# A change to a kernel

A Trainium2 kernel in Tile for eight cores. Each change is traced through the code before it is run; then its result is given, and at the end why.

## The inputs

From the reference program:

~~~python
D_MODEL = 1024
BATCH = 1
SEQ = 1024
DEPTH = 1
N_MIXERS = 2
N_HGRN_LAYERS = (DEPTH + N_MIXERS - 1) // N_MIXERS
N_ATTN_LAYERS = (DEPTH - 1 + N_MIXERS - 1) // N_MIXERS
HGRN_HEAD_DIM = 128
HGRN_HEADS = D_MODEL // HGRN_HEAD_DIM
HGRN_CHUNK = 64
ATTN_HEADS = 16
ATTN_HEAD_DIM = D_MODEL // ATTN_HEADS
DILATED_GROUPS = ((128, 1), (512, 4), (2048, 16))
N_GROUPS = len(DILATED_GROUPS)
ATTN_BLOCK = 128
MLP_HIDDEN = 4 * D_MODEL
NORM_EPS = 1e-6
kernel_name = "hybrid_hgrn2_dilated_attn_trunk"
_drawn_inputs = setup_float32
def setup_float32(seed: int = 0) -> dict:
    key = jax.random.key(0)
    ks = jax.random.split(key, 13)
    nrm = lambda k, shape: jax.random.normal(k, shape, jnp.float32)
    d = D_MODEL
    return {
        "x": nrm(ks[0], (BATCH, SEQ, d)),
        "norm_mix": 1.0 + 0.02 * nrm(ks[1], (DEPTH, d)),
        "norm_mlp": 1.0 + 0.02 * nrm(ks[2], (DEPTH, d)),
        "norm_final": 1.0 + 0.02 * nrm(ks[3], (d,)),
        "hgrn_w_in": nrm(ks[4], (N_HGRN_LAYERS, d, 4 * d)) * d ** -0.5,
        "hgrn_lower_bound": 0.5 * nrm(ks[5], (N_HGRN_LAYERS, d)),
        "hgrn_out_norm": 1.0 + 0.02 * nrm(ks[6], (N_HGRN_LAYERS, d)),
        "hgrn_w_out": nrm(ks[7], (N_HGRN_LAYERS, d, d)) * d ** -0.5,
        "attn_w_qkv": nrm(ks[8], (N_ATTN_LAYERS, d, N_GROUPS * 3 * d)) * d ** -0.5,
        "attn_w_out": nrm(ks[9], (N_ATTN_LAYERS, d, d)) * d ** -0.5,
        "mlp_w1": nrm(ks[10], (DEPTH, d, MLP_HIDDEN)) * d ** -0.5,
        "mlp_w2": nrm(ks[11], (DEPTH, MLP_HIDDEN, d)) * MLP_HIDDEN ** -0.5,
    }
def setup_float32(seed=0):
    import zlib
    import numpy as np
    out = dict(_drawn_inputs(seed))
    spreads = {}
    factors = {'norm_mix': 3.256, 'norm_mlp': 10.342, 'norm_final': 9.034, 'hgrn_out_norm': 4.951}
    for name, (base, spread) in spreads.items():
        noise = np.random.default_rng([zlib.crc32(name.encode()), seed]).standard_normal(out[name].shape)
        drawn = base * np.exp(spread * noise) if base else spread * noise
        out[name] = __import__('jax').numpy.asarray(drawn.astype(out[name].dtype))
    for name, factor in factors.items():
        out[name] = (out[name] * factor).astype(out[name].dtype)
    return out
def setup_inputs():
    return {k: jnp.asarray(v).astype(jnp.bfloat16) for k, v in setup_float32(0).items()}
~~~

## The kernel

This version passes the check below.

~~~python
import numpy as np
import ml_dtypes
import concourse.bass as bass
import concourse.tile as tile
from concourse import mybir
F32 = mybir.dt.float32
BF16 = mybir.dt.bfloat16
U8 = mybir.dt.uint8
ACT = mybir.ActivationFunctionType
ALU = mybir.AluOpType
GROUPS = [list(range(8))]
EPS = 1e-6
D = 1024
NL = 6
PE = mybir.EngineType.PE
SP = mybir.EngineType.SP
def input_shard_spec():
    return {}
def _consts():
    ident = np.eye(128, dtype=np.float32).astype(ml_dtypes.bfloat16)
    m = np.zeros((128, NL, 32), dtype=np.uint8)
    s = np.arange(32)[:, None]
    t = np.arange(32)[None, :]
    one = np.zeros((NL, 32, 32), dtype=np.uint8)
    one[0] = s == t
    for l in range(5):
        one[l + 1] = ((s >> (l + 1)) == (t >> (l + 1))) & (((t >> l) & 1) == 1) & (((s >> l) & 1) == 0)
    for j in range(4):
        m[32 * j:32 * j + 32] = one.transpose(1, 0, 2)
    return ident, m
def kernel(tc: tile.TileContext, ins: dict, outs: list) -> None:
    nc = tc.nc
    x = ins["x"]
    w_in = ins["hgrn_w_in"]
    w_out = ins["hgrn_w_out"]
    w1 = ins["mlp_w1"]
    w2 = ins["mlp_w2"]
    out = outs[0]
    SYNC = mybir.DependencyInfo(mybir.DependencyClass.Sync, mybir.DependencyReason.DATA)
    ident_np, mask_np = _consts()
    ident_d = nc.inline_tensor(ident_np, name="ident_c")
    mask_d = nc.inline_tensor(mask_np.reshape(128, NL * 32), name="mask_c")
    W2A = 12
    with tc.sbuf_pool(name="wts", bufs=1) as wts, tc.sbuf_pool(name="keep", bufs=1) as keep, \
            tc.psum_pool(name="ps", bufs=1) as ps, tc.manual_schedule():
        w1_sb = wts.tile([128, 8, 4096], BF16, name="w1_sb")
        w2_sb = wts.tile([128, W2A, 1024], BF16, name="w2_sb")
        wo_sb = wts.tile([128, 8, 1024], BF16, name="wo_sb")
        ident = keep.tile([128, 128], BF16, name="ident")
        masks = keep.tile([128, NL, 32], U8, name="masks")
        g_mix = keep.tile([128, 8], BF16, name="g_mix")
        g_mixf = keep.tile([128, 8], F32, name="g_mixf")
        g_mlp = keep.tile([128, 8], BF16, name="g_mlp")
        g_on = keep.tile([128, 8], BF16, name="g_on")
        g_fin = keep.tile([128, 1024], BF16, name="g_fin")
        nhalf = keep.tile([128, 8], F32, name="nhalf")
        rstd = keep.tile([128, 8], F32, name="rstd")
        ss = keep.tile([128, 8], F32, name="ss")
        st = keep.tile([128, 8], F32, name="st")
        og = [keep.tile([128, 4, 128], BF16, name=f"og{h}") for h in range(2)]
        ogx = [keep.tile([128, 4, 128], BF16, name=f"ogx{h}") for h in range(2)]
        xown = keep.tile([128, 1024], BF16, name="xown")
        xoT = keep.tile([128, 8, 128], BF16, name="xoT")
        x1T = keep.tile([128, 8, 128], BF16, name="x1T")
        x1g = keep.tile([128, 8, 128], BF16, name="x1g")
        a = keep.tile([128, 32, 128], BF16, name="a")
        fall = keep.tile([128, 8, 1024], BF16, name="fall")
        zeros = keep.tile([128, 512], BF16, name="zeros")
        nc.vector.memset(zeros[:], 0.0)
        nc.scalar.preload_act_table(ACT.Sigmoid)
        nc.vector.memset(nhalf[:], -0.5)
        nc.scalar.dma_start(out=ident[:], in_=ident_d[:, :])
        chain = []
        def load(eng, o, i, depth=None):
            ins_ = eng.dma_start(out=o, in_=i)
            if depth is not None and len(chain) >= depth:
                tc.add_manual_dep(ins_.ins, chain[-depth].name, SYNC)
            chain.append(ins_.ins)
        with tc.collective(replica_groups=GROUPS, shared_outs=[ogx[0][:], ogx[1][:]], sems=2) as cc:
            with tc.sbuf_pool(name="ph1", bufs=1) as ph1, tc.sbuf_pool(name="hp", bufs=2) as hp:
                win_sb = ph1.tile([128, 8, 4, 128], BF16, name="win_sb")
                xT = ph1.tile([128, 8, 1024], BF16, name="xT")
                xts = [fall[:, c, :] for c in range(8)]
                V = ph1.tile([128, 8, 128], BF16, name="V")
                gs = ph1.tile([128, 8, 128], BF16, name="gs")
                S32 = ph1.tile([128, 128], F32, name="S32")
                def load_w(j):
                    load(nc.sync, win_sb[:, :, j, :],
                         w_in[0, :, bass.ds(pid * 128 + j * 1024, 128)].rearrange("(k p) n -> p k n", p=128))
                for c in range(4):
                    load(nc.sync, xts[c], x[0, c * 128:(c + 1) * 128, :])
                pid = nc.sync.partition_id()
                load_w(1)
                with nc.allow_non_contiguous_dma(reason="small gains"):
                    load(nc.sync, g_mix[:], ins["norm_mix"][0, :].rearrange("(k p) -> p k", p=128))
                load_w(0)
                for c in range(4, 8):
                    load(nc.sync, xts[c], x[0, c * 128:(c + 1) * 128, :])
                load(nc.sync, masks[:].rearrange("p a b -> p (a b)"), mask_d[:, :])
                load_w(2)
                load_w(3)
                load(nc.sync, xown[:], x[0].rearrange("(c r p) d -> c r p d", c=8, r=8)[:, bass.ds(pid, 1), :, :])
                with nc.allow_non_contiguous_dma(reason="small gains"):
                    load(nc.sync, g_on[:], ins["hgrn_out_norm"][0, :].rearrange("(k p) -> p k", p=128))
                    load(nc.sync, g_mlp[:], ins["norm_mlp"][0, :].rearrange("(k p) -> p k", p=128))
                for i in range(4):
                    load(nc.sync, wo_sb[:, 2 * i:2 * i + 2, :],
                         w_out[0, i * 256:(i + 1) * 256, :].rearrange("(h p) n -> p h n", p=128), 3)
                for i in range(16):
                    load(nc.sync, w1_sb[:, :, i * 256:(i + 1) * 256],
                         w1[0, :, i * 256:(i + 1) * 256].rearrange("(k p) n -> p k n", p=128), 3)
                load(nc.sync, g_fin[:], ins["norm_final"][:].unsqueeze(0).to_broadcast([128, 1024]))
                for i in range(W2A // 2):
                    load(nc.sync, w2_sb[:, 2 * i:2 * i + 2, :],
                         w2[0, i * 256:(i + 1) * 256, :].rearrange("(m p) n -> p m n", p=128), 3)
                def scale_w(j, eng, k0=0, k1=8):
                    eng.tensor_tensor(out=win_sb[:, k0:k1, j, :], in0=win_sb[:, k0:k1, j, :],
                                      in1=g_mix[:, k0:k1].unsqueeze(2).to_broadcast([128, k1 - k0, 128]), op=ALU.mult)
                def warm(n):
                    wps = ps.tile([128, 512], F32, name="ig", bufs=2)
                    for _ in range(n):
                        nc.tensor.matmul(wps[:], zeros[:, 0:128], zeros[:], start=True, stop=True)
                def sq(c, eng):
                    junk = ph1.tile([128, 1024], BF16, name="junk", bufs=1)
                    if eng == "act":
                        nc.scalar.activation(out=junk[:], in_=xts[c], func=ACT.Square, accum_out=ss[:, c:c + 1])
                    else:
                        nc.vector.scalar_tensor_tensor(out=junk[:], in0=xts[c], scalar=1.0, in1=xts[c], op0=ALU.mult,
                                                       op1=ALU.mult, accum_out=ss[:, c:c + 1])
                def rs(c):
                    nc.gpsimd.tensor_scalar(out=rstd[:, c:c + 1], in0=ss[:, c:c + 1], scalar1=1.0 / D, scalar2=EPS,
                                            op0=ALU.mult, op1=ALU.add)
                    nc.gpsimd.tensor_tensor(out=rstd[:, c:c + 1], in0=rstd[:, c:c + 1], in1=nhalf[:, 0:1], op=ALU.pow)
                def sc(c):
                    nc.vector.tensor_scalar(out=xts[c], in0=xts[c], scalar1=rstd[:, c:c + 1], scalar2=None, op0=ALU.mult)
                tps = {}
                def tr(c):
                    tps[c] = ps.tile([128, 8, 128], BF16, name="tp", bufs=2)
                    for k in range(8):
                        nc.tensor.transpose(tps[c][:, k, :], fall[:, c, k * 128:(k + 1) * 128], ident[:])
                def ev(c, eng):
                    if eng == "act":
                        nc.scalar.copy(out=xT[:, :, c * 128:(c + 1) * 128], in_=tps[c][:])
                    else:
                        nc.vector.tensor_copy(out=xT[:, :, c * 128:(c + 1) * 128], in_=tps[c][:])
                class Half:
                    pass
                def start(h):
                    H = Half()
                    H.h = h
                    H.cs = slice(h * 512, (h + 1) * 512)
                    H.F = [hp.tile([128, 512 >> l], F32, name=f"F{l}") for l in range(8)]
                    H.kB = hp.tile([128, 512], BF16, name="kB")
                    H.qs = hp.tile([128, 512], BF16, name="qs")
                    H.qA = hp.tile([128, 512], BF16, name="qA")
                    H.P32 = hp.tile([128, 4, 32], BF16, name="P32")
                    H.PT = hp.tile([128, 4, 128], BF16, name="PT")
                    nc.gpsimd.memset(H.P32[:], 0.0)
                    nc.gpsimd.memset(H.PT[:], 0.0)
                    return H
                def proj_f(H, u, n=4):
                    if u == 0:
                        H.fT = ps.tile([128, 512], F32, name="qf", bufs=2)
                    for k in range(u * 8 // n, (u + 1) * 8 // n):
                        nc.tensor.matmul(H.fT[:], win_sb[:, k, 1, :], xT[:, k, H.cs], start=(k == 0), stop=(k == 7))
                    if u == n - 1:
                        nc.scalar.activation(out=H.F[0][:], in_=H.fT[:], func=ACT.Sigmoid)
                        nc.scalar.activation(out=H.kB[:], in_=H.fT[:], func=ACT.Sigmoid, scale=-1.0)
                def proj_q(H, u, n=4):
                    if u == 0:
                        H.qT = ps.tile([128, 512], F32, name="qf", bufs=2)
                    for k in range(u * 8 // n, (u + 1) * 8 // n):
                        nc.tensor.matmul(H.qT[:], win_sb[:, k, 0, :], xT[:, k, H.cs], start=(k == 0), stop=(k == 7))
                    if u == n - 1:
                        sq = ph1.tile([128, 512], F32, name="sq")
                        nc.scalar.activation(out=sq[:], in_=H.qT[:], func=ACT.Sigmoid)
                        nc.vector.scalar_tensor_tensor(out=H.qs[:], in0=H.qT[:], scalar=128.0 ** -0.5, in1=sq[:],
                                                       op0=ALU.mult, op1=ALU.mult)
                        nc.vector.tensor_tensor(out=H.qA[:], in0=H.qs[:], in1=H.F[0][:], op=ALU.mult)
                igs = {}
                def proj_ig(c, u):
                    if u == 0:
                        igs[c] = ps.tile([128, 256], F32, name="ig", bufs=2)
                    ig = igs[c]
                    for k in range(4 * u, 4 * u + 4):
                        nc.tensor.matmul(ig[:], xT[:, k, c * 128:(c + 1) * 128],
                                         win_sb[:, k, 2:4, :].rearrange("p a b -> p (a b)"),
                                         start=(k == 0), stop=(k == 7))
                    if u == 1:
                        sg = hp.tile([128, 128], F32, name="sg")
                        nc.scalar.copy(out=V[:, c, :], in_=ig[:, 0:128])
                        nc.scalar.activation(out=sg[:], in_=ig[:, 128:256], func=ACT.Sigmoid)
                        nc.vector.tensor_tensor(out=gs[:, c, :], in0=ig[:, 128:256], in1=sg[:], op=ALU.mult)
                def ftree(H, l):
                    pr = H.F[l][:].rearrange("p (n two) -> p n two", two=2)
                    nc.vector.tensor_tensor(out=H.F[l + 1][:], in0=pr[:, :, 0], in1=pr[:, :, 1], op=ALU.mult)
                def upd(H, l):
                    w = 1 << l
                    n = 512 // (2 * w)
                    qv = H.qA[:].rearrange("p (n two w) -> p n two w", two=2, w=w)
                    kv = H.kB[:].rearrange("p (n two w) -> p n two w", two=2, w=w)
                    fv = H.F[l][:].rearrange("p (n two) -> p n two", two=2)
                    f0 = fv[:, :, 0:1].to_broadcast([128, n, w])
                    f1 = fv[:, :, 1:2].to_broadcast([128, n, w])
                    nc.vector.tensor_tensor(out=qv[:, :, 1, :], in0=qv[:, :, 1, :], in1=f0, op=ALU.mult)
                    nc.gpsimd.tensor_tensor(out=kv[:, :, 0, :], in0=kv[:, :, 0, :], in1=f1, op=ALU.mult)
                def level(H, lv):
                    qA, kB, PT = H.qA, H.kB, H.PT
                    if lv <= 5:
                        qq = H.qs if lv == 0 else qA
                        S = ps.tile([128, 4, 32], F32, name="S", bufs=2)
                        for c in range(4):
                            for j in range(4):
                                o = c * 128 + 32 * j
                                nc.tensor.matmul(S[32 * j:32 * j + 32, c, :], kB[:, o:o + 32], qq[:, o:o + 32],
                                                 start=True, stop=True)
                        if lv > 0:
                            upd(H, lv - 1)
                        nc.vector.copy_predicated(H.P32[:], masks[:, lv:lv + 1, :].to_broadcast([128, 4, 32]), S[:])
                        ftree(H, lv)
                    elif lv == 6:
                        S5 = ps.tile([128, 4, 32], F32, name="S", bufs=2)
                        for c in range(4):
                            for jj in range(2):
                                o = c * 128 + 64 * jj
                                nc.tensor.matmul(S5[64 * jj:64 * jj + 32, c, :], kB[:, o:o + 32], qA[:, o + 32:o + 64],
                                                 start=True, stop=True)
                        upd(H, 5)
                        ftree(H, 6)
                        for jj in range(2):
                            nc.scalar.copy(out=PT[64 * jj:64 * jj + 32, :, 64 * jj + 32:64 * jj + 64],
                                           in_=S5[64 * jj:64 * jj + 32, :, :])
                        for j in range(4):
                            nc.vector.tensor_copy(out=PT[32 * j:32 * j + 32, :, 32 * j:32 * j + 32],
                                                  in_=H.P32[32 * j:32 * j + 32, :, :])
                    else:
                        S6 = ps.tile([128, 4, 64], F32, name="S", bufs=2)
                        for c in range(4):
                            o = c * 128
                            nc.tensor.matmul(S6[0:64, c, :], kB[:, o:o + 64], qA[:, o + 64:o + 128], start=True, stop=True)
                        upd(H, 6)
                        nc.scalar.copy(out=PT[0:64, :, 64:128], in_=S6[0:64, :, :])
                state = {"bf": None}
                def finish_a(H):
                    kt_ps = ps.tile([128, 4, 128], BF16, name="S", bufs=2)
                    for c in range(4):
                        nc.tensor.transpose(kt_ps[:, c, :], H.kB[:, c * 128:(c + 1) * 128], ident[:])
                    H.kT = hp.tile([128, 4, 128], BF16, name="kT")
                    nc.scalar.copy(out=H.kT[:], in_=kt_ps[:])
                def finish_b(H):
                    h = H.h
                    H.U = ps.tile([128, 4, 128], F32, name="S", bufs=2)
                    for c in range(4 if h == 0 else 3):
                        nc.tensor.matmul(H.U[:, c, :], H.kT[:, c, :], V[:, 4 * h + c, :], start=True, stop=True)
                    H.O = ps.tile([128, 4, 128], F32, name="S", bufs=2)
                    H.so = hp.tile([128, 4], F32, name="so")
                    H.ro = hp.tile([128, 4], F32, name="ro")
                    H.sb = [state["bf"]]
                def chain_s(H, c):
                    if H.h == 1 and c == 3:
                        return
                    if H.sb[c] is None:
                        nc.vector.tensor_copy(out=S32[:], in_=H.U[:, c, :])
                    else:
                        nc.vector.scalar_tensor_tensor(out=S32[:], in0=S32[:], scalar=H.F[7][:, c:c + 1], in1=H.U[:, c, :],
                                                       op0=ALU.mult, op1=ALU.add)
                    sbf = hp.tile([128, 128], BF16, name="sbf", bufs=4)
                    nc.vector.tensor_copy(out=sbf[:], in_=S32[:])
                    H.sb.append(sbf)
                    state["bf"] = sbf
                def out_o(H, c):
                    first = H.sb[c] is None
                    nc.tensor.matmul(H.O[:, c, :], H.PT[:, c, :], V[:, 4 * H.h + c, :], start=True, stop=first)
                    if not first:
                        nc.tensor.matmul(H.O[:, c, :], H.qA[:, c * 128:(c + 1) * 128], H.sb[c][:], start=False, stop=True)
                    junk2 = hp.tile([128, 128], BF16, name="junk2")
                    nc.scalar.activation(out=junk2[:], in_=H.O[:, c, :], func=ACT.Square, accum_out=H.so[:, c:c + 1])
                    nc.gpsimd.tensor_scalar(out=H.ro[:, c:c + 1], in0=H.so[:, c:c + 1], scalar1=1.0 / 128, scalar2=EPS,
                                            op0=ALU.mult, op1=ALU.add)
                    nc.gpsimd.tensor_tensor(out=H.ro[:, c:c + 1], in0=H.ro[:, c:c + 1], in1=nhalf[:, 0:1], op=ALU.pow)
                def out_g(H, c):
                    nc.vector.scalar_tensor_tensor(out=og[H.h][:, c, :], in0=H.O[:, c, :], scalar=H.ro[:, c:c + 1],
                                                   in1=gs[:, 4 * H.h + c, :], op0=ALU.mult, op1=ALU.mult)
                def finish_c(H):
                    out_o(H, 0)
                    chain_s(H, 0)
                    out_o(H, 1)
                    chain_s(H, 1)
                    out_g(H, 0)
                    out_o(H, 2)
                    chain_s(H, 2)
                    out_g(H, 1)
                    out_o(H, 3)
                    out_g(H, 2)
                    out_g(H, 3)
                def send(h):
                    return cc.remote_dma_broadcast_einops(
                        ogx[h][:].rearrange("p a b -> p (a b)"), og[h][:].rearrange("p a b -> p (a b)"),
                        remote_sem=cc.sems[h], rearrange="R (S p) f -> S (R p) f")
                def arrive(h, inc):
                    cc.wait_inc(cc.sems[h], inc, acquire=[ogx[h][:]])
                def own_T():
                    tpx = ps.tile([128, 8, 128], BF16, name="tp", bufs=2)
                    for k in range(8):
                        nc.tensor.transpose(tpx[:, k, :], xown[:, k * 128:(k + 1) * 128], ident[:])
                    nc.scalar.copy(out=xoT[:], in_=tpx[:])
                def mix_a(h):
                    hs = slice(64 * h, 64 * h + 64)
                    tpo = ps.tile([128, 4, 8, 16], BF16, name="tp", bufs=2)
                    for c in range(4):
                        nc.tensor.transpose(tpo[:, c, :, :].rearrange("p a b -> p (a b)"), ogx[h][:, c, :], ident[:])
                    oT = keep.tile([128, 8, 4, 16], BF16, name="oT", bufs=2)
                    nc.vector.tensor_tensor(out=oT[:], in0=tpo[:].rearrange("p c h t -> p h c t"),
                                            in1=g_on[:].unsqueeze(2).unsqueeze(3).to_broadcast([128, 8, 4, 16]), op=ALU.mult)
                    mx = ps.tile([128, 8, 64], F32, name="tp", bufs=2)
                    for d in range(8):
                        for hh in range(8):
                            nc.tensor.matmul(mx[:, d, :], wo_sb[:, hh, d * 128:(d + 1) * 128],
                                             oT[:, hh, :, :].rearrange("p a b -> p (a b)"), start=(hh == 0), stop=(hh == 7))
                        if d % 4 == 3:
                            ds = slice(d - 3, d + 1)
                            nc.vector.tensor_tensor(out=x1T[:, ds, hs], in0=mx[:, ds, :], in1=xoT[:, ds, hs], op=ALU.add)
                            nc.vector.tensor_tensor(out=x1g[:, ds, hs], in0=x1T[:, ds, hs],
                                                    in1=g_mlp[:, ds].unsqueeze(2).to_broadcast([128, 4, 64]), op=ALU.mult)
                def mlp1(h, g):
                    hs = slice(64 * h, 64 * h + 64)
                    hps = ps.tile([128, 8, 64], F32, name="qf", bufs=2)
                    for m in range(8):
                        mm = 8 * g + m
                        for k in range(8):
                            nc.tensor.matmul(hps[:, m, :], w1_sb[:, k, mm * 128:(mm + 1) * 128], x1g[:, k, hs],
                                             start=(k == 0), stop=(k == 7))
                    r = keep.tile([128, 8, 64], F32, name="r", bufs=2)
                    nc.scalar.activation(out=r[:], in_=hps[:], func=ACT.Relu)
                    nc.vector.tensor_tensor(out=a[:, 8 * g:8 * g + 8, hs], in0=r[:], in1=r[:], op=ALU.mult)
                A = start(0)
                B = start(1)
                warm(9)
                for c in range(4):
                    sq(c, "act")
                    rs(c)
                sc(0)
                tr(0)
                warm(1)
                sc(1)
                tr(1)
                warm(1)
                ev(0, "dve")
                sc(2)
                tr(2)
                warm(1)
                ev(1, "act")
                sc(3)
                tr(3)
                warm(1)
                ev(2, "dve")
                ev(3, "dve")
                scale_w(1, nc.vector)
                scale_w(0, nc.gpsimd)
                for c in (4, 5, 6):
                    sq(c, "act")
                    rs(c)
                    sc(c)
                proj_f(A, 0, 1)
                sq(7, "dve")
                rs(7)
                proj_q(A, 0, 1)
                tr(4)
                tr(5)
                ev(4, "act")
                sc(7)
                tr(6)
                ev(5, "dve")
                tr(7)
                scale_w(2, nc.gpsimd)
                level(A, 0)
                ev(6, "act")
                ev(7, "act")
                proj_f(B, 0)
                proj_f(B, 1)
                level(A, 1)
                proj_f(B, 2)
                proj_f(B, 3)
                level(A, 2)
                scale_w(3, nc.vector, 0, 4)
                proj_q(B, 0)
                proj_q(B, 1)
                level(A, 3)
                scale_w(3, nc.vector, 4, 8)
                proj_q(B, 2)
                proj_q(B, 3)
                level(A, 4)
                proj_ig(0, 0)
                proj_ig(0, 1)
                level(A, 5)
                proj_ig(1, 0)
                proj_ig(1, 1)
                level(A, 6)
                level(B, 0)
                proj_ig(2, 0)
                level(A, 7)
                proj_ig(2, 1)
                level(B, 1)
                finish_a(A)
                proj_ig(3, 0)
                proj_ig(3, 1)
                level(B, 2)
                finish_b(A)
                finish_c(A)
                chain_s(A, 3)
                inc = send(0)
                proj_ig(4, 0)
                level(B, 3)
                proj_ig(4, 1)
                level(B, 4)
                proj_ig(5, 0)
                proj_ig(5, 1)
                level(B, 5)
                proj_ig(6, 0)
                proj_ig(6, 1)
                level(B, 6)
                proj_ig(7, 0)
                proj_ig(7, 1)
                level(B, 7)
                own_T()
                finish_a(B)
                finish_b(B)
                finish_c(B)
                arrive(0, inc)
                inc = send(1)
                mix_a(0)
                for g in range(4):
                    mlp1(0, g)
                arrive(1, inc)
        with tc.sbuf_pool(name="ph2", bufs=1) as ph2:
            w2b = ph2.tile([128, 32 - W2A, 1024], BF16, name="w2b")
            for i in range((32 - W2A) // 2):
                load(nc.sync, w2b[:, 2 * i:2 * i + 2, :],
                     w2[0, (W2A + 2 * i) * 128:(W2A + 2 * i + 2) * 128, :].rearrange("(m p) n -> p m n", p=128), 3)
            mix_a(1)
            gather = tc.collective(replica_groups=GROUPS, shared_outs=[fall[:]], sems=1)
            cc = gather.__enter__()
            for g in range(4):
                mlp1(1, g)
            x1p = ps.tile([128, 1024], BF16, name="tp", bufs=2)
            for k in range(8):
                nc.tensor.transpose(x1p[:, k * 128:(k + 1) * 128], x1T[:, k, :], ident[:])
            x1 = ph2.tile([128, 1024], F32, name="x1")
            nc.scalar.copy(out=x1[:], in_=x1p[:])
            junk3 = ph2.tile([128, 1024], BF16, name="junk3")
            nc.scalar.activation(out=junk3[:], in_=x1[:], func=ACT.Square, accum_out=st[:, 0:1])
            nc.gpsimd.tensor_scalar(out=st[:, 1:2], in0=st[:, 0:1], scalar1=1.0 / D, scalar2=EPS, op0=ALU.mult, op1=ALU.add)
            nc.vector.reciprocal(out=st[:, 2:3], in_=st[:, 1:2])
            x2 = ph2.tile([128, 1024], F32, name="x2")
            fin = ph2.tile([128, 1024], BF16, name="fin")
            y = [ps.tile([128, 512], F32, name="ig", bufs=2) for n in range(2)]
            for m in range(32):
                for n in range(2):
                    sl = slice(n * 512, (n + 1) * 512)
                    nc.tensor.matmul(y[n][:], a[:, m, :], w2_sb[:, m, sl] if m < W2A else w2b[:, m - W2A, sl],
                                     start=(m == 0), stop=(m == 31))
            for n in range(2):
                sl = slice(n * 512, (n + 1) * 512)
                nc.vector.scalar_tensor_tensor(out=x2[:, sl], in0=y[n][:], scalar=st[:, 2:3], in1=x1[:, sl],
                                               op0=ALU.mult, op1=ALU.add)
                junk4 = ph2.tile([128, 512], BF16, name="junk4")
                nc.scalar.activation(out=junk4[:], in_=x2[:, sl], func=ACT.Square, accum_out=st[:, 3 + n:4 + n])
            nc.vector.tensor_tensor(out=st[:, 5:6], in0=st[:, 3:4], in1=st[:, 4:5], op=ALU.add)
            nc.gpsimd.tensor_scalar(out=st[:, 6:7], in0=st[:, 5:6], scalar1=1.0 / D, scalar2=EPS, op0=ALU.mult, op1=ALU.add)
            nc.gpsimd.tensor_tensor(out=st[:, 7:8], in0=st[:, 6:7], in1=nhalf[:, 0:1], op=ALU.pow)
            nc.vector.scalar_tensor_tensor(out=fin[:], in0=x2[:], scalar=st[:, 7:8], in1=g_fin[:], op0=ALU.mult, op1=ALU.mult)
            inc = cc.remote_dma_broadcast_einops(fall[:], fin[:], remote_sem=cc.sems[0], repeat="R p f -> S p R f")
            cc.wait_inc(cc.sems[0], inc, acquire=[fall[:]])
            gather.__exit__(None, None, None)
            ov = out[0].rearrange("(c r p) d -> r c p d", c=8, r=8)
            for r8 in range(8):
                nc.sync.dma_start(out=ov[r8], in_=fall[:, r8, :])
~~~

## The check

Each version is built for the chip and then run in the instruction-level simulator with its race detector on. The run must end, and the outputs must be finite and agree with the reference within bounds. A version can fail by a data race, a semaphore race, a deadlock, NaN or inf, wrong values, a read of memory that it has not written, or a refusal by the build. The simulator fills memory that was never written with NaN and refuses most reads of bytes that still belong to an earlier tile. Tile gives a tile its slot at its first write; tiles of one tag take their slots in the order in which the code first writes them, while other ready work may be reordered; a deadlock over slots is found when the kernel is built.

## Change 1, to the kernel above

~~~diff
--- before.py
+++ after.py
@@ -116,8 +116,8 @@
                 def scale_w(j, eng, k0=0, k1=8):
                     eng.tensor_tensor(out=win_sb[:, k0:k1, j, :], in0=win_sb[:, k0:k1, j, :],
                                       in1=g_mix[:, k0:k1].unsqueeze(2).to_broadcast([128, k1 - k0, 128]), op=ALU.mult)
-                def warm(n):
-                    wps = ps.tile([128, 512], F32, name="ig", bufs=2)
+                def warm(n, name="ig"):
+                    wps = ps.tile([128, 512], F32, name=name, bufs=2)
                     for _ in range(n):
                         nc.tensor.matmul(wps[:], zeros[:, 0:128], zeros[:], start=True, stop=True)
                 def sq(c, eng):
@@ -249,10 +249,10 @@
                     nc.scalar.copy(out=H.kT[:], in_=kt_ps[:])
                 def finish_b(H):
                     h = H.h
-                    H.U = ps.tile([128, 4, 128], F32, name="S", bufs=2)
+                    H.U = ps.tile([128, 4, 128], F32, name="qf", bufs=2)
                     for c in range(4 if h == 0 else 3):
                         nc.tensor.matmul(H.U[:, c, :], H.kT[:, c, :], V[:, 4 * h + c, :], start=True, stop=True)
-                    H.O = ps.tile([128, 4, 128], F32, name="S", bufs=2)
+                    H.O = ps.tile([128, 4, 128], F32, name="ig", bufs=2)
                     H.so = hp.tile([128, 4], F32, name="so")
                     H.ro = hp.tile([128, 4], F32, name="ro")
                     H.sb = [state["bf"]]
@@ -275,24 +275,26 @@
                         nc.tensor.matmul(H.O[:, c, :], H.qA[:, c * 128:(c + 1) * 128], H.sb[c][:], start=False, stop=True)
                     junk2 = hp.tile([128, 128], BF16, name="junk2")
                     nc.scalar.activation(out=junk2[:], in_=H.O[:, c, :], func=ACT.Square, accum_out=H.so[:, c:c + 1])
-                    nc.gpsimd.tensor_scalar(out=H.ro[:, c:c + 1], in0=H.so[:, c:c + 1], scalar1=1.0 / 128, scalar2=EPS,
+                def out_r(H, c):
+                    nc.gpsimd.tensor_scalar(out=H.ro[:, c:c + 2], in0=H.so[:, c:c + 2], scalar1=1.0 / 128, scalar2=EPS,
                                             op0=ALU.mult, op1=ALU.add)
-                    nc.gpsimd.tensor_tensor(out=H.ro[:, c:c + 1], in0=H.ro[:, c:c + 1], in1=nhalf[:, 0:1], op=ALU.pow)
+                    nc.gpsimd.tensor_tensor(out=H.ro[:, c:c + 2], in0=H.ro[:, c:c + 2], in1=nhalf[:, 0:2], op=ALU.pow)
                 def out_g(H, c):
                     nc.vector.scalar_tensor_tensor(out=og[H.h][:, c, :], in0=H.O[:, c, :], scalar=H.ro[:, c:c + 1],
                                                    in1=gs[:, 4 * H.h + c, :], op0=ALU.mult, op1=ALU.mult)
-                def finish_c(H):
+                def finish_c(H, between=lambda i: None):
                     out_o(H, 0)
                     chain_s(H, 0)
                     out_o(H, 1)
                     chain_s(H, 1)
-                    out_g(H, 0)
+                    out_r(H, 0)
                     out_o(H, 2)
                     chain_s(H, 2)
-                    out_g(H, 1)
+                    between(0)
                     out_o(H, 3)
-                    out_g(H, 2)
-                    out_g(H, 3)
+                    out_r(H, 2)
+                    for c in range(4):
+                        out_g(H, c)
                 def send(h):
                     return cc.remote_dma_broadcast_einops(
                         ogx[h][:].rearrange("p a b -> p (a b)"), og[h][:].rearrange("p a b -> p (a b)"),
@@ -355,78 +357,83 @@
                 warm(1)
                 ev(2, "dve")
                 ev(3, "dve")
-                scale_w(1, nc.vector)
-                scale_w(0, nc.gpsimd)
+                scale_w(1, nc.gpsimd)
+                scale_w(0, nc.vector)
                 for c in (4, 5, 6):
                     sq(c, "act")
                     rs(c)
                     sc(c)
                 proj_f(A, 0, 1)
-                sq(7, "dve")
+                proj_q(A, 0, 1)
+                sq(7, "act")
                 rs(7)
-                proj_q(A, 0, 1)
                 tr(4)
                 tr(5)
+                scale_w(2, nc.gpsimd)
+                level(A, 0)
                 ev(4, "act")
                 sc(7)
+                ev(5, "dve")
                 tr(6)
-                ev(5, "dve")
+                ev(6, "act")
+                level(A, 1)
                 tr(7)
-                scale_w(2, nc.gpsimd)
-                level(A, 0)
-                ev(6, "act")
-                ev(7, "act")
+                ev(7, "dve")
+                level(A, 2)
+                scale_w(3, nc.vector, 0, 4)
                 proj_f(B, 0)
                 proj_f(B, 1)
-                level(A, 1)
+                level(A, 3)
+                scale_w(3, nc.vector, 4, 8)
                 proj_f(B, 2)
                 proj_f(B, 3)
-                level(A, 2)
-                scale_w(3, nc.vector, 0, 4)
+                level(A, 4)
+                proj_ig(0, 0)
                 proj_q(B, 0)
                 proj_q(B, 1)
-                level(A, 3)
-                scale_w(3, nc.vector, 4, 8)
+                level(A, 5)
                 proj_q(B, 2)
                 proj_q(B, 3)
-                level(A, 4)
-                proj_ig(0, 0)
                 proj_ig(0, 1)
-                level(A, 5)
+                level(A, 6)
                 proj_ig(1, 0)
                 proj_ig(1, 1)
-                level(A, 6)
-                level(B, 0)
+                level(A, 7)
                 proj_ig(2, 0)
-                level(A, 7)
                 proj_ig(2, 1)
-                level(B, 1)
                 finish_a(A)
                 proj_ig(3, 0)
                 proj_ig(3, 1)
+                level(B, 0)
+                finish_b(A)
+                finish_c(A, lambda i: level(B, 1))
+                inc = send(0)
+                chain_s(A, 3)
                 level(B, 2)
-                finish_b(A)
-                finish_c(A)
-                chain_s(A, 3)
-                inc = send(0)
+                warm(2, "tp")
                 proj_ig(4, 0)
                 level(B, 3)
+                warm(2, "tp")
                 proj_ig(4, 1)
                 level(B, 4)
+                warm(2, "tp")
                 proj_ig(5, 0)
                 proj_ig(5, 1)
                 level(B, 5)
+                warm(2, "tp")
                 proj_ig(6, 0)
                 proj_ig(6, 1)
                 level(B, 6)
+                warm(2, "tp")
                 proj_ig(7, 0)
                 proj_ig(7, 1)
                 level(B, 7)
+                warm(2, "tp")
                 own_T()
                 finish_a(B)
                 finish_b(B)
+                arrive(0, inc)
                 finish_c(B)
-                arrive(0, inc)
                 inc = send(1)
                 mix_a(0)
                 for g in range(4):
~~~

### Trace

1. The diff, hunk by hunk.
- `warm(n, name="ig")`: the tag is now a parameter; the tile stays [128, 512] F32, 2 KiB, one bank.
- `finish_b`: `H.U` moves from tag S to qf, `H.O` from S to ig. Both are [128, 4, 128] F32, one bank.
- `out_o` loses its two gpsimd instructions; `out_r(H, c)` does them on columns c:c+2 of `H.so`, `H.ro` and `nhalf`.
- `finish_c`: `out_r(0)` follows `out_o(1)`, `between(0)` precedes `out_o(3)`, and all four `out_g` come last.
- Schedule: `scale_w(1)` and `scale_w(0)` swap engines; `proj_q(A)` precedes `sq(7)`, now on ACT; `tr(6)`, `tr(7)` and their evacuations interleave with levels 0 to 2 of A; B's projections move later; `level(B, 0)` and `level(B, 1)` move into A's finish; `chain_s(A, 3)` follows `send(0)`; six `warm(2, "tp")` are added; `arrive(0, inc)` precedes `finish_c(B)`.

2. PSUM space. Tags ig, tp, qf and S have two buffers each: eight slots. tp holds [128, 8, 128] BF16 = 2048 bytes, and the warm tile is 512 × 4 = 2048 bytes. No slot grows past a bank, and the total is the eight banks the Trainium skill gives per partition.

3. Tag qf by hand. First writes run fT(A) slot 0, qT(A) slot 1, fT(B) slot 0, qT(B) slot 1, U(A) slot 0, U(B) slot 1, then the `hps` tiles. Can U(A) meet a live fT(B)? The readers of fT(B) are two ACT sigmoids emitted at `proj_f(B, 3)`, long before `finish_b(A)`. U(B) follows qT(B), whose last reader is the DVE multiply producing `H.qs`. The last reader of U(A) is `chain_s(A, 3)`, emitted before `finish_b(B)` and before any `mlp1`. No release lies behind its own waiter.

4. Tag ig. After the opening warm tiles come ig0, ig1, ig2, ig3, O(A), ig4, ig5, ig6, ig7, O(B), y0, y1. O(A) takes ig2's place; its readers (`V` copy, sigmoid, `gs` multiply) come with `proj_ig(2, 1)`. Then ig4 follows ig3, finished before `finish_b(A)`. ig5 follows O(A), last read by `out_g(A, 3)`, which precedes `send(0)`. O(B) follows ig6, y0 follows ig7, y1 follows O(B); all are read earlier in text. ig0 stays open across `proj_q(B, 0)` to `(B, 3)`, but those write qf banks. The Trainium skill confines the clearing by a first matmul to its own bank, so ig0's partial sum survives until `proj_ig(0, 1)`.

5. Tag S now carries only level tiles and the two `kt_ps`. Around the seam: S6 of `level(A, 7)`, kt(A), S of `level(B, 0)`, S of `level(B, 1)`. kt(A) is evacuated by ACT within `finish_a(A)`, so `level(B, 1)` can take its slot. The copy_predicated of `level(B, 0)` frees the next.

6. Tag tp at the start. `tr(4)` and `tr(5)` take the slots of tps[2] and tps[3], whose `ev` calls precede. `tr(6)` needs tps[4] released by `ev(4, "act")`. Is a cycle possible? ACT reaches `ev(4)` after the A sigmoids and `sq(7)`; none depends on `tr(6)`. `tr(7)` needs `ev(5, "dve")`, which on DVE follows the copy_predicated of `level(A, 0)` and `sc(7)`. `sc(7)` needs `rs(7)` on gpsimd, which needs `sq(7)`. gpsimd before that holds `scale_w(1)` and earlier `rs` calls. The PE matmuls of `level(A, 0)` stand before `tr(6)`. The chain is acyclic.

7. Added warm matmuls in tp. Do tiles nobody reads block a slot? Their only accessor is PE itself, and each pair is complete in text before the next. The first pair follows `ev(7, "dve")` and `ev(6, "act")`. `own_T` then takes a slot whose last access is a PE write. `zeros` is memset at the top and is wide enough. The first transpose of `tpx` overwrites fresh data: all eight k blocks are written before the copy to `xoT`.

8. xT and weights. `proj_f(A)` and `proj_q(A)` read columns 0 to 511, evacuated by `ev(0)` to `ev(3)`. `proj_f(B, 0)` reads 512 to 1023; `ev(7)` is earlier than it. `scale_w(1, nc.gpsimd)` and `scale_w(0, nc.vector)` have SBUF operands, legal on either engine, and both precede `proj_f(A, 0, 1)`. `proj_ig(0, 0)` needs blocks 2 and 3: `scale_w(2)` comes before `level(A, 0)`, and both halves of `scale_w(3)` end before `proj_f(B, 2)`. No unscaled weight is read.

9. `sq(7, "act")` writes junk (one buffer) and `ss[:, 7:8]`. It reads `xts[7]` before `sc(7)` overwrites it in place. The order read, `rs(7)`, scale, `tr(7)` is kept.

10. `out_r`. For c = 0 it reads so[0:2], written by the accumulators of `out_o(0)` and `out_o(1)`; both precede. For c = 2 it reads so[2:4], after `out_o(3)`. `nhalf[:, 0:2]` is -0.5 from the memset of all eight columns. The pow has 2-column operands throughout, all in SBUF, so gpsimd may hold it. Each `out_g(c)` reads ro[c] after its `out_r`. Values match the per-column form.

11. O bank sharing. Each c opens with start=True and closes before the next c opens. Clearing bits of the bank leaves earlier columns' data, and no earlier column accumulates again. ACT reads column c while PE wants column c+1, and the later `out_g` reads share a bank with ACT's Square reads; Tile orders same-bank accesses of one tensor between engines. The late `out_g` reads find intact columns.

12. Recurrence. In `finish_c(A)`, sb grows None, s0, s1, s2; `out_o(3)` reads s2 made by `chain_s(2)` before `between(0)`. `level(B, 1)` on PE needs B's kB and qA after level 0, independent of A's finish. `chain_s(A, 3)` after `send(0)` writes S32 and s3, not og[0]. `finish_b(B)` then takes state["bf"] = s3. sbf has four buffers: s4 replaces s0, last read by `out_o(A, 1)`. The seven tiles rotate safely.

13. Levels for B. `level(B, 0)` needs kB, qs, qA and F[0], all complete by `proj_q(B, 3)`. Levels 0, 1, 2 to 7 keep ascending order, so each `upd` finds its F tree level.

14. `arrive(0, inc)` before `finish_c(B)`: does it get the right inc, and can cores wait in a ring? `inc` still holds the value from `send(0)`; `send(1)` reassigns it afterwards. Every core issues `send(0)` after A's finish, which waits on no peer's data. Whichever engine takes the wait, B's finish only starts later. `send(1)` uses sems[1], waited by the unchanged `arrive(1, inc)`. `mix_a(0)` still follows the acquire of ogx[0]. The wait's own lowering is not printed.

15. Weighing. No fault was met. The riskiest new access is O(A) and O(B) in the ig rotation shared with `proj_ig`; the four `out_g` before `send(0)` and the completed `proj_ig(6, 1)` close it. The moved wait is second, closed by sends that depend on no peer's data. The forecast is a pass.

Verdict before the run: it passes the check (chance of passing: 89 in 100).

### Result

The version passed the check.

## Why change 1 passed

A near version deadlocked:

~~~text
concourse.bass_interp.DeadlockException: Deadlock detected!
Tile S_668 (needed by I-669, InstMatmult from kernel.py::215) is waiting for a slot of tag 'S' (without tag= or offset=, a tile's tag is its name) of pool 'ps' (bufs=2); all of that tag's slots are held by S_643, S_648.
If the tiles on a line above must be live at the same time, raise bufs= for their tag or give some of them another tag.
Core 0, ins I-670, InstMatmult from kernel.py::215 deadlocked waiting for instruction I-669, InstMatmult from kernel.py::215 to start in instruction I-670
[cut]
~~~

From that version to this one (the hunks that bear on the fault; one other is left out):

~~~diff
--- before.py
+++ after.py
@@ -250,8 +250,8 @@
                 def finish_b(H):
                     h = H.h
-                    H.U = ps.tile([128, 4, 128], F32, name="S", bufs=2)
+                    H.U = ps.tile([128, 4, 128], F32, name="qf", bufs=2)
                     for c in range(4 if h == 0 else 3):
                         nc.tensor.matmul(H.U[:, c, :], H.kT[:, c, :], V[:, 4 * h + c, :], start=True, stop=True)
-                    H.O = ps.tile([128, 4, 128], F32, name="S", bufs=2)
+                    H.O = ps.tile([128, 4, 128], F32, name="ig", bufs=2)
                     H.so = hp.tile([128, 4], F32, name="so")
                     H.ro = hp.tile([128, 4], F32, name="ro")
@@ -276,22 +276,24 @@
                     junk2 = hp.tile([128, 128], BF16, name="junk2")
                     nc.scalar.activation(out=junk2[:], in_=H.O[:, c, :], func=ACT.Square, accum_out=H.so[:, c:c + 1])
-                    nc.gpsimd.tensor_scalar(out=H.ro[:, c:c + 1], in0=H.so[:, c:c + 1], scalar1=1.0 / 128, scalar2=EPS,
+                def out_r(H, c):
+                    nc.gpsimd.tensor_scalar(out=H.ro[:, c:c + 2], in0=H.so[:, c:c + 2], scalar1=1.0 / 128, scalar2=EPS,
                                             op0=ALU.mult, op1=ALU.add)
-                    nc.gpsimd.tensor_tensor(out=H.ro[:, c:c + 1], in0=H.ro[:, c:c + 1], in1=nhalf[:, 0:1], op=ALU.pow)
+                    nc.gpsimd.tensor_tensor(out=H.ro[:, c:c + 2], in0=H.ro[:, c:c + 2], in1=nhalf[:, 0:2], op=ALU.pow)
                 def out_g(H, c):
                     nc.vector.scalar_tensor_tensor(out=og[H.h][:, c, :], in0=H.O[:, c, :], scalar=H.ro[:, c:c + 1],
                                                    in1=gs[:, 4 * H.h + c, :], op0=ALU.mult, op1=ALU.mult)
-                def finish_c(H):
+                def finish_c(H, between=lambda i: None):
                     out_o(H, 0)
                     chain_s(H, 0)
                     out_o(H, 1)
                     chain_s(H, 1)
-                    out_g(H, 0)
+                    out_r(H, 0)
                     out_o(H, 2)
                     chain_s(H, 2)
-                    out_g(H, 1)
+                    between(0)
                     out_o(H, 3)
-                    out_g(H, 2)
-                    out_g(H, 3)
+                    out_r(H, 2)
+                    for c in range(4):
+                        out_g(H, c)
                 def send(h):
                     return cc.remote_dma_broadcast_einops(
@@ -405,32 +407,27 @@
                 level(B, 0)
                 finish_b(A)
-                out_o(A, 0)
-                chain_s(A, 0)
-                out_o(A, 1)
-                chain_s(A, 1)
-                level(B, 1)
-                out_g(A, 0)
-                out_o(A, 2)
-                chain_s(A, 2)
-                out_g(A, 1)
-                out_o(A, 3)
-                out_g(A, 2)
-                out_g(A, 3)
+                finish_c(A, lambda i: level(B, 1))
                 inc = send(0)
                 chain_s(A, 3)
                 level(B, 2)
+                warm(2, "tp")
                 proj_ig(4, 0)
                 level(B, 3)
+                warm(2, "tp")
                 proj_ig(4, 1)
                 level(B, 4)
+                warm(2, "tp")
                 proj_ig(5, 0)
                 proj_ig(5, 1)
                 level(B, 5)
+                warm(2, "tp")
                 proj_ig(6, 0)
                 proj_ig(6, 1)
                 level(B, 6)
+                warm(2, "tp")
                 proj_ig(7, 0)
                 proj_ig(7, 1)
                 level(B, 7)
+                warm(2, "tp")
                 own_T()
                 finish_a(B)
~~~

The tightest place is `finish_c(A, lambda i: level(B, 1))`: `level(B, 1)` makes a new S tile between `out_o(H, 2)` and `out_o(H, 3)`, while U and O of half A are still needed. `H.U = ps.tile([128, 4, 128], F32, name="qf", bufs=2)` and the same line with `name="ig"` for `H.O` keep both out of tag S. There `level(B, 1)` needs only the slot of `kt_ps`, which `finish_a(A)` already copied to `H.kT`.

The near version kept both in S, with `level(B, 1)` before `out_o(A, 2)`. Its message says S_668 waits while S_643 and S_648 hold both slots; these are U and O of A, the two S tiles first written just before that of `level(B, 1)`, and the numbers fit: the four matmuls of U fill 644 to 647. U is released after `chain_s(A, 3)`, O after `out_g(A, 3)`. O needs the matmuls of `out_o(A, 2)` and `out_o(A, 3)`, which stand behind the waiting matmul on the tensor engine. `chain_s(A, 3)` reads none of them, but on the vector engine it stands behind the copy_predicated of `level(B, 1)`, which reads the waiting tile, and behind `out_g(A, 3)`. Moving the call to `between(0)` alone would leave the cycle, because `out_o(H, 3)` still follows (not run).

In the first kernel U and O also used S, but `level(B, 1)` and `level(B, 2)` preceded `finish_b(A)`, and `level(B, 3)` followed `chain_s(A, 3)`.

The rule, from the message and the queues: at its next tile's first write, one of a tag's slots must be free, or come free through work that does not stand behind that write.

On a chip. No chip run of this version is shown, and a pass in the simulator leaves that open.

The trace in hindsight. The forecast was right. Step 5 decided it: with U and O gone, S holds "only level tiles and the two `kt_ps`", and steps 3 and 4 close the new rotations in qf and ig.

Step 1 is false in one detail: it puts `nhalf` at columns c:c+2, while the code always reads `nhalf[:, 0:2]`, as step 10 says.

Step 13 is false in "`level(B, 0)` needs kB, qs, qA and F[0]": at level 0 the code takes `qq = H.qs` and skips `upd`, so qA is not read.

Step 14 is false in "Whichever engine takes the wait, B's finish only starts later": `cc.wait_inc` holds no engine by default; later accesses to `ogx[0]` wait, and B's finish makes none. It admitted that the wait's lowering is not printed. The result settles the moved `arrive(0, inc)` and the slot rotations for the simulator.

To carry over. When work that makes a new tile of a tag is moved into the middle of another stage, count the tiles of that tag still live there and check whether their last users are queued behind the new tile's first write.
